# A change to a kernel

A Trainium2 kernel in Tile for eight cores. Each change is traced through the code before it is run; then its result is given, and at the end why.

## The inputs

From the reference program:

~~~python
D_MODEL = 2048
BATCH = 1
SEQ = 512
DEPTH = 1
N_MIXERS = 3
HEAD_DIM = 64
N_HEADS = D_MODEL // HEAD_DIM
N_KV = N_HEADS // 8
GQA_GROUP = N_HEADS // N_KV
Q_DIM = N_HEADS * HEAD_DIM
KV_DIM = N_KV * HEAD_DIM
ATTN_SCALE = HEAD_DIM ** -0.5
BLOCK = 128
SWA_WINDOW = 128
DIL_PATTERNS = ((128, 1), (512, 4), (2048, 16))
N_DIL = len(DIL_PATTERNS)
IDX_HEADS = 16
IDX_DIM = 64
TOPK_MAX = 256
D_FF = 256 * math.ceil(8 * D_MODEL / (3 * 256))
DEEPNORM_ALPHA = (2 * DEPTH) ** 0.25
DEEPNORM_BETA = (8 * DEPTH) ** -0.25
LN_EPS = 1e-5
A_IN = Q_DIM + 2 * KV_DIM
B_IN = N_DIL * (Q_DIM + 2 * KV_DIM)
C_SPLITS = (Q_DIM, Q_DIM + KV_DIM, Q_DIM + 2 * KV_DIM,
            Q_DIM + 2 * KV_DIM + IDX_HEADS * IDX_DIM,
            Q_DIM + 2 * KV_DIM + IDX_HEADS * IDX_DIM + IDX_DIM)
C_IN = C_SPLITS[-1] + IDX_HEADS
kernel_name = 'hybrid_swa_dilated_dsa_deepnorm'
_drawn_inputs = setup_float32
def setup_float32(seed: int = 0) -> dict:
    key = jax.random.key(0)
    ks = jax.random.split(key, 12)
    n_a, n_b, n_c = (_n_layers_of(m) for m in range(N_MIXERS))
    def nrm(k, shape, scale):
        return jax.random.normal(k, shape, jnp.float32) * scale
    out_scale = Q_DIM ** -0.5 * DEEPNORM_BETA
    return {
        'x': nrm(ks[0], (BATCH, SEQ, D_MODEL), 1.0),
        'a_w_in': nrm(ks[1], (n_a, D_MODEL, A_IN), D_MODEL ** -0.5),
        'a_sinks': nrm(ks[2], (n_a, N_HEADS), 0.5),
        'a_w_out': nrm(ks[3], (n_a, Q_DIM, D_MODEL), out_scale),
        'b_w_in': nrm(ks[4], (n_b, D_MODEL, B_IN), D_MODEL ** -0.5),
        'b_w_out': nrm(ks[5], (n_b, Q_DIM, D_MODEL), out_scale),
        'c_w_in': nrm(ks[6], (n_c, D_MODEL, C_IN), D_MODEL ** -0.5),
        'c_w_out': nrm(ks[7], (n_c, Q_DIM, D_MODEL), out_scale),
        'ln_g': 1.0 + nrm(ks[8], (DEPTH, 2, D_MODEL), 0.02),
        'ln_b': nrm(ks[9], (DEPTH, 2, D_MODEL), 0.02),
        'ffn_w_gate_up': nrm(ks[10], (DEPTH, D_MODEL, 2 * D_FF), D_MODEL ** -0.5),
        'ffn_w_down': nrm(ks[11], (DEPTH, D_FF, D_MODEL), D_FF ** -0.5 * DEEPNORM_BETA),
    }
def setup_float32(seed=0):
    import zlib
    import numpy as np
    out = dict(_drawn_inputs(seed))
    spreads = {}
    factors = {'a_sinks': 3.987}
    for name, (base, spread) in spreads.items():
        noise = np.random.default_rng([zlib.crc32(name.encode()), seed]).standard_normal(out[name].shape)
        drawn = base * np.exp(spread * noise) if base else spread * noise
        out[name] = __import__('jax').numpy.asarray(drawn.astype(out[name].dtype))
    for name, factor in factors.items():
        out[name] = (out[name] * factor).astype(out[name].dtype)
    return out
def setup_inputs():
    return {k: jnp.asarray(v).astype(jnp.bfloat16) for k, v in setup_float32(0).items()}
~~~

## The kernel

This version passes the check below.

~~~python
import numpy as np
import concourse.bass as bass
from concourse import mybir
BF = mybir.dt.bfloat16
F32 = mybir.dt.float32
A = mybir.AluOpType
F = mybir.ActivationFunctionType
AX = mybir.AxisListType
ALPHA = float(2.0 ** 0.25)
EPS = 1e-5
D = 2048
KC = 16
NQ = 4
ALL = [list(range(8))]
def input_shard_spec():
    eight = ("core_a", "core_b", "hbm")
    return {
        "a_sinks": (None, eight),
        "a_w_out": (None, None, eight),
        "ffn_w_down": (None, None, eight),
    }
def kernel(tc, ins, outs):
    with tc.manual_schedule():
        _body(tc, ins, outs)
def _body(tc, ins, outs):
    nc = tc.nc
    x, w_in, sinks = ins["x"], ins["a_w_in"], ins["a_sinks"]
    w_out, w_gu, w_dn = ins["a_w_out"], ins["ffn_w_gate_up"], ins["ffn_w_down"]
    ln_g, ln_b = ins["ln_g"], ins["ln_b"]
    out = outs[0]
    slopes_np = (2.0 ** (-8.0 * np.arange(1, 33) / 32)).astype(np.float32).reshape(8, 4)
    slopes_d = nc.inline_tensor(slopes_np, name="alibi_slopes")
    def bs(q):
        return slice(q * 128, (q + 1) * 128)
    def kp(ap):
        return ap.rearrange("(k p) c -> p k c", p=128)
    def after(inst, dep):
        tc.add_manual_dep(inst.ins, dep.ins.name, mybir.DependencyInfo(mybir.DependencyClass.Sync, mybir.DependencyReason.DATA), reason="load order")
    with (
        tc.sbuf_pool(name="w", bufs=1) as wp,
        tc.sbuf_pool(name="c", bufs=1) as cp,
        tc.sbuf_pool(name="t", bufs=2) as tp,
        tc.sbuf_pool(name="cc", bufs=1) as ccp,
        tc.psum_pool(name="ps", bufs=1) as pp,
    ):
        def ps(shape, dt, tag):
            return pp.tile(shape, dt, name="ps_" + tag, tag=tag, bufs={"tr": 2, "sc": 2, "mm": 3, "st": 1}[tag])
        oTa = ccp.tile([128, NQ * 2048], BF, name="oTa")
        oT = [oTa[:, 2048 * q:2048 * q + 2048].rearrange("p (r c f) -> p r c f", r=8, c=2) for q in range(NQ)]
        zT = ccp.tile([128, NQ, KC, 130], BF, name="zT")
        st = ccp.tile([128, 2, 8, 4], F32, name="st")
        hTa = ccp.tile([128, 40, 512], BF, name="hTa")
        hT = [hTa[:, 8 * j:8 * j + 8, :] for j in range(5)]
        x0T = hTa[:, 0:4, :].rearrange("p a (s c) -> p (a s) c", s=4)
        xaT = [None] + [hTa[:, 4 * q:4 * q + 4, :].rearrange("p a (g k t) -> p (a g) k t", g=2, t=16) for q in range(1, NQ)]
        hTt = ccp.tile([128, 8, 256], BF, name="hTt")
        st2 = ccp.tile([128, NQ, 8, 6], F32, name="st2")
        wkv = hTa[:, 36:40, :].rearrange("p a (s c) -> p (a s) c", s=4).rearrange("p (s k) c -> p s k c", k=2)
        kvx = [hTa[:, 32 + q, :].rearrange("p (r f) -> p r f", r=8) for q in range(NQ)]
        yall = [oTa[:, 2048 * t:2048 * t + 2048].rearrange("p (r f) -> p r f", r=8) for t in range(NQ)]
        shared = [oTa[:], zT[:], st[:], hTa[:], hTt[:], st2[:]]
        with tc.collective(replica_groups=ALL, shared_outs=shared, sems=31) as cc:
            sems = list(cc.sems)
            def send(dst, src, pat, kind="repeat"):
                s = sems.pop(0)
                inc = cc.remote_dma_broadcast_einops(dst, src, remote_sem=s, **{kind: pat})
                cc.wait_inc(s, inc, acquire=[dst])
            hsem, hinc, hacq = sems.pop(0), [0], []
            def hsend(dst, src):
                hinc[0] += cc.remote_dma_broadcast_einops(dst, src, remote_sem=hsem, repeat="R p f -> S p R f")
                hacq.append(dst)
            def ld(o, i, eng=None):
                return (eng or nc.sync).dma_start(out=o, in_=i)
            tpid = nc.tensor.partition_id()
            front_cm = tc.sbuf_pool(name="front", bufs=1)
            fp = front_cm.__enter__()
            wq = fp.tile([128, KC, 256], BF, name="wq")
            wo = fp.tile([128, KC, 256], BF, name="wo")
            wg = wp.tile([128, KC, 640], BF, name="wg")
            wu = wp.tile([128, KC, 640], BF, name="wu")
            wt = wp.tile([128, KC, 256], BF, name="wt")
            wuf = wu[:].rearrange("p k c -> p (k c)")
            kvr = wuf[:, 0:1024].rearrange("p (k c) -> p k c", k=2)
            kvd = wuf[:, 1024:3072].rearrange("p (s k c) -> p s k c", s=8, k=2)
            wtf = wt[:].rearrange("p k c -> p (k c)")
            x0 = wtf[:, 0:2048]
            xo = wtf[0:48, 2048:4096]
            ld(x0, x[0, 0:128, :])
            sp = nc.sync.partition_id()
            ld(kvr, w_in[0, bass.ds(sp * 256, 256), 2048:2560].rearrange("(k p) c -> p k c", p=128))
            ld(xo, x[0, 128:512, :].rearrange("(t r) f -> t r f", r=8)[:, bass.ds(sp, 1), :].rearrange("t r f -> t (r f)"))
            for i in range(4):
                ld(wq[:, 4 * i:4 * i + 4, :], kp(w_in[0, 512 * i:512 * i + 512, bass.ds(sp * 256, 256)]))
            ap_ = nc.scalar.partition_id()
            slope = cp.tile([128, 4], F32, name="slope")
            ld(slope[:], slopes_d[bass.ds(ap_, 1), :].rearrange("a h -> (a h)").partition_broadcast(128), nc.scalar)
            sk_b = cp.tile([128, 4], BF, name="sk_b")
            ld(sk_b[:], sinks[0, :].partition_broadcast(128), nc.scalar)
            warm = cp.tile([128, 512], BF, name="warm")
            nc.vector.memset(warm[:], 0.0)
            ident_b = cp.tile([128, 128], BF, name="ident_b")
            nc.vector.memset(ident_b[:], 0.0)
            nc.gpsimd.affine_select(out=ident_b[:], in_=ident_b[:], compare_op=A.not_equal, fill=1.0, base=0, pattern=[[-1, 128]], channel_multiplier=1)
            ones_b = cp.tile([128, 128], BF, name="ones_b")
            nc.vector.memset(ones_b[:], 1.0)
            mhalf = cp.tile([128, 2], F32, name="mhalf")
            nc.vector.memset(mhalf[:], -0.5)
            dm = cp.tile([128, 256], F32, name="dm")
            nc.gpsimd.iota(dm[:], pattern=[[-1, 256]], base=128, channel_multiplier=1, allow_small_or_imprecise_dtypes=True)
            nc.gpsimd.affine_select(out=dm[:], in_=dm[:], compare_op=A.is_ge, fill=1e30, base=128, pattern=[[-1, 256]], channel_multiplier=1)
            nc.gpsimd.affine_select(out=dm[:], in_=dm[:], compare_op=A.is_ge, fill=1e30, base=-1, pattern=[[1, 256]], channel_multiplier=-1)
            bias = cp.tile([128, 4, 256], F32, name="bias")
            sink = cp.tile([128, 4], F32, name="sink")
            qT = cp.tile([128, 2, 512], BF, name="qT")
            kvT = cp.tile([128, 512], BF, name="kvT")
            kT2 = cp.tile([128, 512], BF, name="kT2")
            v = cp.tile([128, NQ, 64], BF, name="v")
            def xr(q, k):
                return x0T[:, k, :] if q == 0 else xaT[q][:, :, k, :]
            def xo_view(ap, q):
                return ap if q == 0 else ap.rearrange("p (t r) -> p r t", t=16)
            qps, kps, vps, att, pts, ptp, ops, ons, ots, sps = ({} for _ in range(10))
            marks = {}
            HO = [0, 2, 1, 3]
            def qproj0():
                p = [ps([128, 128], F32, "mm") for c in range(2)]
                for k in range(KC):
                    for c in range(2):
                        nc.tensor.matmul(p[c][:], lhsT=wq[:, k, c * 128:(c + 1) * 128], rhs=xr(0, k), start=(k == 0), stop=(k == KC - 1))
                for c in range(2):
                    nc.scalar.activation(out=qT[:, c, bs(0)], in_=p[c][:], func=F.Copy, scale=-0.125)
            def qproj(q, c):
                if c == 0:
                    return
                for k in range(KC):
                    nc.tensor.matmul(xo_view(qps[q][:, c, :], q), lhsT=wq[:, k, c * 128:(c + 1) * 128], rhs=xr(q, k), start=(k == 0), stop=(k == KC - 1))
            def q_evac(q):
                nc.scalar.activation(out=qT[:, :, bs(q)], in_=qps[q][:], func=F.Copy, scale=-0.125)
            kvh = {}
            vpair = []
            half = tpid % 2
            apair = ap_ // 2
            def kvproj(q):
                p = kps[q] = ps([128, 64 if q else 128], F32, "mm")
                if q:
                    qps[q] = ps([128, 2, 128], F32, "mm")
                for k in range(KC):
                    if q:
                        nc.tensor.matmul(xo_view(qps[q][:, 0, :], q), lhsT=wq[:, k, 0:128], rhs=xr(q, k), start=(k == 0), stop=(k == KC - 1))
                    if q == 0:
                        o, r = p[:], xr(0, k)
                    else:
                        o, r = p[:].rearrange("p (t r) -> p r t", t=8), xaT[q][:, :, k, bass.ds(half * 8, 8)]
                    nc.tensor.matmul(o, lhsT=wkv[:, k // 2, k % 2, :], rhs=r, start=(k == 0), stop=(k == KC - 1))
            def kv_half(q):
                kvh[q] = tp.tile([128, 64], BF, name="kvh", bufs=4)
                marks["kvh", q] = nc.vector.tensor_copy(kvh[q][:], kps[q][:])
            def kv_send(q):
                send(kvx[q], kvh[q][:], "R p f -> S p R f")
            def kv_evac(q):
                if q == 0:
                    marks["kv0"] = nc.vector.tensor_copy(kvT[:, bs(q)], kps[q][:])
                    return
                nc.vector.tensor_copy(kvT[:, bs(q)].rearrange("p (r f) -> p r f", r=2), kvx[q][:, bass.ds(vpair[0] * 2, 2), :])
            def k_dup(q):
                if q == 0:
                    nc.scalar.copy(kT2[64:128, bs(q)], kvT[0:64, bs(q)])
                    return
                nc.scalar.copy(kT2[64:128, bs(q)].rearrange("p (r f) -> p r f", r=2), kvx[q][0:64, bass.ds(apair * 2, 2), :])
            def vtrans(q):
                vps[q] = ps([128, 64], BF, "st")
                nc.tensor.transpose(vps[q][:], kvT[64:128, bs(q)], ident_b[64:128, 64:128])
            def v_evac(q):
                nc.vector.tensor_copy(v[:, q, :], vps[q][:])
            class Att:
                pass
            def smm(n):
                a = att[n] = Att()
                a.k0 = 0 if n else 1
                a.W = (2 - a.k0) * 128
                ks = slice((n - 1 + a.k0) * 128, (n + 1) * 128)
                a.s = tp.tile([128, 4, 256], F32, name="s_sb")
                a.nm = tp.tile([128, 4], F32, name="nm")
                a.den = tp.tile([128, 4], F32, name="den")
                a.es = tp.tile([128, 4], F32, name="es")
                a.r = tp.tile([128, 4], F32, name="r")
                a.pb = tp.tile([128, 4, 256], BF, name="pb")
                a.ps = [ps([128, 2, 256], F32, "sc") for j in range(2)]
                for h in HO:
                    j = h % 2
                    nc.tensor.matmul(a.ps[j][:, h // 2, 0:a.W], lhsT=qT[64 * j:64 * j + 64, h // 2, bs(n)], rhs=(kT2 if j else kvT)[64 * j:64 * j + 64, ks], start=True, stop=True)
            def smin(n, i):
                a, h = att[n], HO[i]
                marks["min", n, i] = nc.vector.tensor_tensor_reduce(out=a.s[:, h, 0:a.W], in0=a.ps[h % 2][:, h // 2, 0:a.W], in1=bias[:, h, a.k0 * 128:256], scale=1.0,
                                               scalar=sink[:, h:h + 1], op0=A.add, op1=A.min, accum_out=a.nm[:, h:h + 1])
            def sexp(n, i):
                a, h = att[n], HO[i]
                nc.scalar.activation(out=a.pb[:, h, 0:a.W], in_=a.s[:, h, 0:a.W], func=F.Exp, scale=-1.0, bias=a.nm[:, h:h + 1], accum_out=a.den[:, h:h + 1])
            def es_sub(n):
                a = att[n]
                nc.vector.tensor_tensor(out=a.es[:], in0=a.nm[:], in1=sink[:], op=A.subtract)
            def es_exp(n):
                a = att[n]
                nc.scalar.activation(out=a.es[:], in_=a.es[:], func=F.Exp)
            def rcp(n):
                a = att[n]
                nc.vector.tensor_tensor(out=a.r[:], in0=a.den[:], in1=a.es[:], op=A.add)
                marks["rcp", n] = nc.vector.reciprocal(out=a.r[:], in_=a.r[:])
            def ptrans(n, kb):
                a = att[n]
                p = ptp[n, kb] = ps([128, 4, 128], BF, "tr")
                for h in HO:
                    nc.tensor.transpose(p[:, h, :], a.pb[:, h, (kb - a.k0) * 128:(kb - a.k0 + 1) * 128], ident_b[:])
            def pt_evac(n, kb):
                pts[n, kb] = tp.tile([128, 4, 128], BF, name=f"pt{kb}")
                (nc.scalar.copy if kb else nc.vector.tensor_copy)(pts[n, kb][:], ptp[n, kb][:])
            def pv(n):
                k0 = att[n].k0
                p = ops[n] = ps([128, 4, 64], F32, "st")
                for h in range(4):
                    for kb in range(k0, 2):
                        nc.tensor.matmul(p[:, h, :], lhsT=pts[n, kb][:, h, :], rhs=v[:, n - 1 + kb, :], start=(kb == k0), stop=(kb == 1))
            def o_norm(n):
                ons[n] = tp.tile([128, 4, 64], BF, name="on")
                nc.vector.tensor_tensor(out=ons[n][:], in0=ops[n][:], in1=att[n].r[:].unsqueeze(2).to_broadcast([128, 4, 64]), op=A.mult)
            def otrans(n):
                ots[n] = ps([128, 2, 128], BF, "st")
                for c in range(2):
                    nc.tensor.transpose(ots[n][:, c, :], ons[n][:, 2 * c:2 * c + 2, :].rearrange("p h d -> p (h d)"), ident_b[:])
            oos = {}
            def o_evac(n):
                oos[n] = tp.tile([128, 2, 128], BF, name="oo")
                marks["oo", n] = nc.scalar.copy(oos[n][:], ots[n][:])
            def o_send(n):
                send(oT[n], oos[n][:], "R p c f -> S p R c f")
            vpid = nc.vector.partition_id()
            vpair.append(vpid // 2)
            bc = cp.tile([128, NQ, 2, 128], F32, name="bc")
            ax1 = cp.tile([128, NQ, 2, 128], BF, name="ax1")
            zk = [cp.tile([128, 2, 128], BF, name=f"zk{q}") for q in range(NQ)]
            gbc = cp.tile([128, 36], F32, name="gbc")
            gba = cp.tile([128, 4], F32, name="gba")
            ops_ = {}
            def outproj(q, c):
                if c == 0:
                    ops_[q] = ps([128, 2, 128], F32, "mm")
                p = ops_[q]
                if True:
                    for k in range(KC):
                        nc.tensor.matmul(p[:, c, :], lhsT=wo[:, k, c * 128:(c + 1) * 128], rhs=oT[q][:, k // 2, k % 2, :], start=(k == 0), stop=(k == KC - 1))
            z2s = {}
            zgs = {}
            sos = {}
            def zpost(q):
                p = ops_[q]
                z = zk[q]
                if q == 0:
                    nc.vector.scalar_tensor_tensor(out=z[:], in0=x0T[:, bass.ds(vpid * 2, 2), :], scalar=ALPHA, in1=p[:], op0=A.mult, op1=A.add)
                else:
                    for c in range(2):
                        nc.vector.scalar_tensor_tensor(out=z[:, c, :].rearrange("p (t r) -> p r t", t=16), in0=xaT[q][:, :, bass.ds(vpid * 2 + c, 1), :].rearrange("p r k t -> p r (k t)"),
                                                       scalar=ALPHA, in1=p[:, c, :].rearrange("p (t r) -> p r t", t=16), op0=A.mult, op1=A.add)
                zg = tp.tile([128, 2, 128], BF, name="zg")
                for c in range(2):
                    marks["z", q] = nc.vector.tensor_scalar(out=zg[:, c, :], in0=z[:, c, :], scalar1=gbc[:, 32 + c:33 + c], scalar2=None, op0=A.mult)
                zgs[q] = zg
            def z_send(q):
                send(zT[:, q, :, 0:128].rearrange("p (r c) f -> p r c f", c=2), zgs[q][:], "R p c f -> S p R c f")
            def z_square(q):
                z = zk[q]
                z2s[q] = tp.tile([128, 2, 128], BF, name="z2")
                if q < 2:
                    nc.gpsimd.tensor_tensor(out=z2s[q][:], in0=z[:], in1=z[:], op=A.mult)
                else:
                    nc.scalar.activation(out=z2s[q][:], in_=z[:], func=F.Square)
            def stats(q):
                z, z2 = zk[q], z2s[q]
                sp_ = sps[q] = ps([128, 2], F32, "sc" if q < 2 else "mm")
                for c in range(2):
                    nc.tensor.matmul(sp_[:, 0:1], lhsT=z[:, c, :], rhs=ones_b[:, 0:1], start=(c == 0), stop=(c == 1))
                for c in range(2):
                    nc.tensor.matmul(sp_[:, 1:2], lhsT=z2[:, c, :], rhs=ones_b[:, 0:1], start=(c == 0), stop=(c == 1))
            def s_evac(q):
                if q % 2 == 0:
                    sos[q // 2] = tp.tile([128, 4], F32, name="so")
                marks["s", q] = nc.vector.tensor_copy(sos[q // 2][:, 2 * (q % 2):2 * (q % 2) + 2], sps[q][:])
            def s_send(q):
                send(st[:, q // 2], sos[q // 2][:], "R p f -> S p R f")
            dgs = {}
            def ln1(q):
                mv = tp.tile([128, 2, 2], F32, name="mv")
                nc.vector.tensor_reduce(out=mv[:], in_=st[:, q // 2].rearrange("p r (q f) -> p q f r", f=2), axis=AX.X, op=A.add)
                nc.vector.tensor_scalar(out=mv[:], in0=mv[:], scalar1=1.0 / D, scalar2=None, op0=A.mult)
                t = tp.tile([128, 2], F32, name="t1")
                nc.vector.tensor_tensor(out=t[:], in0=mv[:, :, 0], in1=mv[:, :, 0], op=A.mult)
                rs = tp.tile([128, 2], F32, name="rs1")
                nc.vector.scalar_tensor_tensor(out=rs[:], in0=mv[:, :, 1], scalar=EPS, in1=t[:], op0=A.add, op1=A.subtract)
                nc.gpsimd.tensor_tensor(out=mv[:, :, 1], in0=rs[:], in1=mhalf[:], op=A.pow)
                hi = tp.tile([128, 2, 2], BF, name="hi")
                nc.vector.tensor_copy(hi[:], mv[:])
                lo = tp.tile([128, 2, 2], F32, name="lo")
                nc.vector.tensor_tensor(out=lo[:], in0=mv[:], in1=hi[:], op=A.subtract)
                hif = tp.tile([128, 2, 2], F32, name="hif")
                nc.vector.tensor_copy(hif[:], hi[:])
                for qq in range(2):
                    dg = tp.tile([128, 2, 2, 128], BF, name="dg")
                    for a, src in enumerate((hif, lo)):
                        for i in range(2):
                            nc.vector.tensor_scalar(out=dg[:, a, i, :], in0=ident_b[:], scalar1=src[:, qq, i:i + 1], scalar2=None, op0=A.mult)
                    dgs[q + qq] = dg
            def ln1_bc(q0):
                for q in (q0, q0 + 1):
                    dg = dgs[q]
                    p = ps([128, 2, 128], F32, "tr")
                    for a in range(2):
                        nc.tensor.matmul(p[:], lhsT=ones_b[:], rhs=dg[:, a], start=(a == 0), stop=(a == 1))
                    nc.scalar.copy(bc[:, q], p[:])
            def resid(q):
                for c in range(2):
                    t2 = tp.tile([128, 128], F32, name="t2")
                    nc.gpsimd.tensor_tensor(out=t2[:], in0=zk[q][:, c, :], in1=bc[:, q, 0, :], op=A.subtract)
                    nc.gpsimd.tensor_tensor(out=t2[:], in0=t2[:], in1=bc[:, q, 1, :], op=A.mult)
                    nc.gpsimd.tensor_scalar(out=ax1[:, q, c, :], in0=t2[:], scalar1=gba[:, c:c + 1], scalar2=gba[:, 2 + c:3 + c], op0=A.mult, op1=A.add)
            csb = cp.tile([128, 12, 2], F32, name="csb")
            csrc = {}
            ups = {}
            def up(w, j, i, hf, tag, qs=(0, 1)):
                if 0 in qs:
                    ups[j, i, hf] = ps([128, 258], F32, tag)
                p = ups[j, i, hf]
                n0 = 130 if hf == 0 else 128
                for qq in qs:
                    q = hf * 2 + qq
                    N = 130 if q == 0 else 128
                    o0 = n0 if qq else 0
                    for k in range(KC):
                        nc.tensor.matmul(p[:, o0:o0 + N], lhsT=w[:, k, j * 128:(j + 1) * 128], rhs=zT[:, q, k, 0:N], start=(k == 0), stop=(k == KC - 1))
                if hf == 0:
                    csrc[2 * j + i] = p
                    return bass.AP(tensor=p[:].tensor, offset=p[:].offset, ap=[p[:].ap[0], [130, 2], [1, 128]])
                return p[:, 0:256].rearrange("p (q t) -> p q t", t=128)
            def evac(j, pg, pu, mu, rstd, hout):
                vals = []
                for i, ps_ in ((0, pg), (1, pu)):
                    p = csrc.pop(2 * j + i, None)
                    if p is not None:
                        nc.vector.tensor_scalar(out=csb[:, 2 * j + i, 0:1], in0=p[:, 128:129], scalar1=-1.0, scalar2=None, op0=A.mult)
                        nc.vector.tensor_copy(csb[:, 2 * j + i, 1:2], p[:, 129:130])
                    a = tp.tile([128, 256], F32, name=f"ev{i}")
                    av = a[:].rearrange("p (q t) -> p q t", t=128)
                    nc.vector.scalar_tensor_tensor(out=av, in0=mu, scalar=csb[:, 2 * j + i, 0:1], in1=ps_, op0=A.mult, op1=A.add)
                    nc.vector.tensor_tensor(out=av, in0=av, in1=rstd, op=A.mult)
                    vals.append(a)
                sg = tp.tile([128, 256], F32, name="sg")
                nc.scalar.activation(out=sg[:], in_=vals[0][:], func=F.Silu, bias=csb[:, 2 * j, 1:2])
                return nc.vector.scalar_tensor_tensor(out=hout, in0=vals[1][:], scalar=csb[:, 2 * j + 1, 1:2], in1=sg[:], op0=A.add, op1=A.mult)
            hjs = {}
            def evac_own(j, hf, pg, pu):
                if hf == 0:
                    hjs[j] = tp.tile([128, 512], BF, name="hj", bufs=3)
                marks["h", j] = evac(j, pg, pu, bc[:, 2 * hf:2 * hf + 2, 0, :], bc[:, 2 * hf:2 * hf + 2, 1, :], hjs[j][:, hf * 256:(hf + 1) * 256])
                if hf == 1:
                    if j < 4:
                        hsend(hT[j], hjs[j][:])
                    else:
                        send(hT[j], hjs[j][:], "R p f -> S p R f")
            def warmup(n):
                p = ps([128, 512], F32, "mm")
                for i in range(n):
                    nc.tensor.matmul(p[:], lhsT=warm[:, 0:128], rhs=warm[:], start=True, stop=True)
            warmup(5)
            for hf in range(2):
                p = ps([128, 8, 128], BF, "tr")
                for k in range(8):
                    kk = hf * 8 + k
                    nc.tensor.transpose(p[:, k, :], x0[:, kk * 128:(kk + 1) * 128], ident_b[:])
                if hf == 0:
                    nc.vector.tensor_copy(x0T[:, 0:8, :], p[:])
                else:
                    nc.scalar.copy(x0T[:, 8:16, :], p[:])
            for kk in range(2):
                for part in range(2):
                    o = kvd[:, :, kk, part * 64:part * 64 + 64].rearrange("p (g b) c -> p g b c", b=2)
                    i = kvr[:, kk, part * 256:part * 256 + 256].rearrange("p (g c) -> p g c", g=4).unsqueeze(2).to_broadcast([128, 4, 2, 64])
                    marks["kv"] = nc.vector.tensor_copy(o, i)
            send(wkv, kvd, "R p S k c -> S p R k c", kind="rearrange")
            xow = cp.tile([128, 3, 16, 16], BF, name="xow")
            p = ps([128, 16, 64], BF, "st")
            for k in range(16):
                nc.tensor.transpose(p[:, k, 0:48], xo[:, k * 128:(k + 1) * 128], ident_b[0:48, 0:48])
            for q in range(1, NQ):
                (nc.scalar.copy if q == 3 else nc.vector.tensor_copy)(xow[:, q - 1], p[:, :, 16 * q - 16:16 * q])
            xsend = lambda q: send(xaT[q].rearrange("p r k t -> p r (k t)"), xow[:, q - 1].rearrange("p k t -> p (k t)"), "R p f -> S p R f")
            xsend(1)
            nc.vector.tensor_scalar(out=sink[:], in0=sk_b[:], scalar1=-1.0, scalar2=None, op0=A.mult)
            for h in range(4):
                nc.vector.tensor_scalar(out=bias[:, h, :], in0=dm[:], scalar1=slope[:, h:h + 1], scalar2=None, op0=A.mult)
            gbr = cp.tile([36, 128], BF, name="gbr")
            ld(gbr[0:16, :], ln_g[0, 0, :].rearrange("(k p) -> k p", p=128))
            ld(gbr[16:32, :], ln_b[0, 0, :].rearrange("(k p) -> k p", p=128))
            ld(gbr[32:34, :], ln_g[0, 0, bass.ds(sp * 256, 256)].rearrange("(k p) -> k p", p=128))
            ld(gbr[34:36, :], ln_b[0, 0, bass.ds(sp * 256, 256)].rearrange("(k p) -> k p", p=128))
            def load_wo(i, dep):
                after(ld(wo[:, 4 * i:4 * i + 4, :], kp(w_out[0, 512 * i:512 * i + 512, :])), dep)
            def load_wg(i, dep):
                after(ld(wg[:, 4 * i:4 * i + 4, 0:256], kp(w_gu[0, 512 * i:512 * i + 512, bass.ds(sp * 640, 256)])), dep)
            def load_wu(i, dep):
                after(ld(wu[:, 4 * i:4 * i + 4, 0:256], kp(w_gu[0, 512 * i:512 * i + 512, bass.ds(sp * 640 + 5632, 256)])), dep)
            warmup(5)
            gbp = []
            def gb_trans():
                gbp.append(ps([128, 36], BF, "st"))
                nc.tensor.transpose(gbp[0][:], gbr[:], ident_b[0:36, 0:36])
            def gb_evac():
                nc.vector.tensor_copy(gbc[:], gbp[0][:])
                nc.vector.tensor_scalar(out=gba[:], in0=gbc[:, 32:36], scalar1=ALPHA, scalar2=None, op0=A.mult)
                nc.vector.tensor_copy(zT[:, 0, :, 128:130], gbc[:, 0:32].rearrange("p (t k) -> p k t", t=2))
            qproj0()
            kvproj(0)
            kv_evac(0)
            load_wo(0, marks["kv0"])
            load_wo(1, marks["kv0"])
            xsend(3)
            kvproj(1)
            k_dup(0)
            vtrans(0)
            qproj(1, 0)
            kv_half(1)
            smm(0)
            v_evac(0)
            kv_send(1)
            qproj(1, 1)
            smin(0, 0)
            smin(0, 1)
            load_wo(2, marks["min", 0, 1])
            sexp(0, 0)
            smin(0, 2)
            sexp(0, 1)
            smin(0, 3)
            gb_trans()
            kvproj(3)
            xsend(2)
            q_evac(1)
            kv_evac(1)
            gb_evac()
            k_dup(1)
            sexp(0, 3)
            es_sub(0)
            es_exp(0)
            sexp(0, 2)
            rcp(0)
            load_wo(3, marks["rcp", 0])
            load_wg(0, marks["rcp", 0])
            vtrans(1)
            qproj(3, 0)
            smm(1)
            v_evac(1)
            kv_half(3)
            ptrans(0, 1)
            kv_send(3)
            smin(1, 0)
            kvproj(2)
            pt_evac(0, 1)
            smin(1, 1)
            load_wg(1, marks["min", 1, 1])
            sexp(1, 0)
            smin(1, 2)
            k_dup(3)
            kv_evac(3)
            sexp(1, 1)
            smin(1, 3)
            pv(0)
            es_sub(1)
            sexp(1, 2)
            kv_half(2)
            load_wg(2, marks["kvh", 2])
            qproj(3, 1)
            o_norm(0)
            kv_send(2)
            sexp(1, 3)
            es_exp(1)
            otrans(0)
            rcp(1)
            ptrans(1, 0)
            o_evac(0)
            load_wg(3, marks["oo", 0])
            load_wu(0, marks["oo", 0])
            qproj(2, 0)
            ptrans(1, 1)
            k_dup(2)
            pt_evac(1, 0)
            o_send(0)
            qproj(2, 1)
            pt_evac(1, 1)
            kv_evac(2)
            q_evac(3)
            pv(1)
            q_evac(2)
            smm(3)
            o_norm(1)
            smin(3, 0)
            otrans(1)
            outproj(0, 0)
            o_evac(1)
            load_wu(1, marks["oo", 1])
            smin(3, 1)
            sexp(3, 0)
            o_send(1)
            smin(3, 2)
            sexp(3, 1)
            vtrans(2)
            smin(3, 3)
            outproj(0, 1)
            sexp(3, 2)
            es_sub(3)
            v_evac(2)
            es_exp(3)
            sexp(3, 3)
            smm(2)
            zpost(0)
            load_wu(2, marks["z", 0])
            load_wu(3, marks["z", 0])
            ptrans(3, 0)
            vtrans(3)
            ptrans(3, 1)
            pt_evac(3, 0)
            outproj(1, 0)
            z_send(0)
            pt_evac(3, 1)
            v_evac(3)
            z_square(0)
            smin(2, 0)
            rcp(3)
            sexp(2, 0)
            smin(2, 1)
            pv(3)
            outproj(1, 1)
            smin(2, 2)
            sexp(2, 1)
            o_norm(3)
            sexp(2, 2)
            smin(2, 3)
            otrans(3)
            zpost(1)
            up(wg, 0, 0, 0, "mm", [0])
            sexp(2, 3)
            o_evac(3)
            es_sub(2)
            o_send(3)
            es_exp(2)
            ptrans(2, 0)
            z_square(1)
            rcp(2)
            stats(0)
            ptrans(2, 1)
            pt_evac(2, 0)
            up(wu, 0, 1, 0, "sc", [0])
            z_send(1)
            pt_evac(2, 1)
            s_evac(0)
            stats(1)
            pv(2)
            s_evac(1)
            s_send(1)
            outproj(3, 0)
            o_norm(2)
            otrans(2)
            outproj(3, 1)
            o_evac(2)
            ln1(0)
            o_send(2)
            u0 = up(wu, 0, 1, 0, "sc", [1])
            zpost(3)
            z_square(3)
            g0 = up(wg, 0, 0, 0, "mm", [1])
            z_send(3)
            outproj(2, 0)
            outproj(2, 1)
            zpost(2)
            z_square(2)
            z_send(2)
            ln1_bc(0)
            evac_own(0, 0, g0, u0)
            g1 = up(wg, 1, 0, 0, "st")
            for q in (2, 3):
                stats(q)
                s_evac(q)
            s_send(3)
            u1 = up(wu, 1, 1, 0, "sc")
            ln1(2)
            evac_own(1, 0, g1, u1)
            for w, o in ((wg, 0), (wu, 5632)):
                for kh in range(2):
                    l = ld(w[:, 8 * kh:8 * kh + 8, 256:640], kp(w_gu[0, 1024 * kh:1024 * kh + 1024, bass.ds(sp * 640 + (o + 256), 384)]))
                    after(l, marks["s", 3])
            for i in range(2):
                ld(wt[:, :, 128 * i:128 * i + 128], kp(w_gu[0, :, bass.ds((sp // 2) * 128 + (5120 + 5632 * i), 128)]))
            g2 = cp.tile([128, 256], BF, name="g2")
            ld(g2[:], ln_g[0, 1, bass.ds(sp * 256, 256)].partition_broadcast(128))
            b2 = cp.tile([128, 256], BF, name="b2")
            ld(b2[:], ln_b[0, 1, bass.ds(sp * 256, 256)].partition_broadcast(128))
            for j in range(2):
                g = up(wg, j, 0, 1, "mm")
                u = up(wu, j, 1, 1, "sc")
                if j == 0:
                    ln1_bc(2)
                evac_own(j, 1, g, u)
                if j == 0:
                    thalf = ap_ % 2
                    zh0 = oTa[:, 0:KC * 130].rearrange("p (k f) -> p k f", k=KC)
                    zh = [zh0[:, :, 0:128], oTa[:, KC * 130:KC * 258].rearrange("p (k f) -> p k f", k=KC)]
                    nc.scalar.copy(zh0[:, :, 128:130], zT[:, 0, :, 128:130])
                    for qq in range(2):
                        nc.scalar.copy(zh[qq], zT[:, bass.ds(thalf * 2 + qq, 1), :, 0:128].rearrange("p q k f -> p (q k) f"))
            front_cm.__exit__(None, None, None)
            with tc.sbuf_pool(name="back", bufs=1, reuse_waits="tile") as bp:
                wd = bp.tile([128, 44, 256], BF, name="wd")
                for i in range(4):
                    l = ld(wd[:, i * 11:(i + 1) * 11, :], kp(w_dn[0, i * 1408:(i + 1) * 1408, :]))
                    after(l, marks["h", 1])
                resid(0)
                resid(1)
                def own(j):
                    for hf in range(2):
                        tag = "mm" if hf == 0 else "sc"
                        g = up(wg, j, 0, hf, tag)
                        u = up(wu, j, 1, hf, tag)
                        evac_own(j, hf, g, u)
                own(2)
                resid(2)
                resid(3)
                ht = tp.tile([128, 256], BF, name="ht")
                vhalf = vpid % 2
                pss = []
                for i in range(2):
                    p = ps([128, 258], F32, "mm")
                    for k in range(KC):
                        nc.tensor.matmul(p[:, 0:130], lhsT=wt[:, k, i * 128:(i + 1) * 128], rhs=zh0[:, k, :], start=(k == 0), stop=(k == KC - 1))
                    for k in range(KC):
                        nc.tensor.matmul(p[:, 130:258], lhsT=wt[:, k, i * 128:(i + 1) * 128], rhs=zh[1][:, k, :], start=(k == 0), stop=(k == KC - 1))
                    nc.vector.tensor_scalar(out=csb[:, 10 + i, 0:1], in0=p[:, 128:129], scalar1=-1.0, scalar2=None, op0=A.mult)
                    nc.vector.tensor_copy(csb[:, 10 + i, 1:2], p[:, 129:130])
                    pss.append(bass.AP(tensor=p[:].tensor, offset=p[:].offset, ap=[p[:].ap[0], [130, 2], [1, 128]]))
                evac(5, pss[0], pss[1], bc[:, bass.ds(vhalf * 2, 2), 0, :], bc[:, bass.ds(vhalf * 2, 2), 1, :], ht[:])
                hsend(hTt[:], ht[:])
                own(3)
                cc.wait_inc(hsem, hinc[0], acquire=hacq)
                own(4)
                epst = cp.tile([128, 1], F32, name="epst")
                nc.vector.memset(epst[:], EPS)
                nc.scalar.activation(out=epst[0:1, :], in_=epst[0:1, :], func=F.Sqrt)
                nc.vector.memset(epst[:], EPS)
                dps = {}
                def down(t, js, first, last):
                    if first:
                        dps[t] = ps([128, 256], F32, "tr" if t < 2 else "mm")
                    p = dps[t]
                    mms = []
                    for j in js:
                        if j == 5:
                            mms += [(hTt[:, 2 * i + t // 2, (t % 2) * 128:(t % 2) * 128 + 128], wd[:, 40 + i, :], p[:]) for i in range(4)]
                            mms += [(ax1[:, t, c, :], ident_b[:], p[:, c * 128:(c + 1) * 128]) for c in range(2)]
                        else:
                            mms += [(hT[j][:, r, bs(t)], wd[:, 5 * r + j, :], p[:]) for r in range(8)]
                    for i, (l_, r_, o_) in enumerate(mms):
                        nc.tensor.matmul(o_, lhsT=l_, rhs=r_, start=(first and i == 0), stop=(last and i == len(mms) - 1), skip_group_check=True)
                fin = {}
                def fin1(t):
                    s6 = tp.tile([128, 6], F32, name="s6")
                    nc.vector.bn_stats(out=s6[:], in_=dps[t][:])
                    send(st2[:, t], s6[:], "R p f -> S p R f")
                def fin2(t):
                    p = dps[t]
                    mv = tp.tile([128, 2], F32, name="mv2")
                    nc.vector.bn_aggr(out=mv[:], in_=st2[:, t].rearrange("p r f -> p (r f)"))
                    sd = tp.tile([128, 1], F32, name="sd")
                    nc.scalar.activation(out=sd[:], in_=mv[:, 1:2], func=F.Sqrt, bias=epst[:])
                    y1 = tp.tile([128, 256], F32, name="y1")
                    nc.vector.scalar_tensor_tensor(out=y1[:], in0=p[:], scalar=mv[:, 0:1], in1=g2[:], op0=A.subtract, op1=A.mult)
                    nc.vector.reciprocal(out=sd[:], in_=sd[:])
                    y2 = tp.tile([128, 256], BF, name="y2")
                    nc.vector.scalar_tensor_tensor(out=y2[:], in0=y1[:], scalar=sd[:], in1=b2[:], op0=A.mult, op1=A.add)
                    n = 32 if t == 3 else 128
                    for a in range(128 // n):
                        rows = slice(n * a, n * a + n)
                        send(yall[t][rows], y2[rows, :], "R p f -> S p R f")
                        nc.sync.dma_start(out=out[0, t * 128 + rows.start:t * 128 + rows.stop, :], in_=yall[t][rows].rearrange("p r f -> p (r f)"))
                early = [0, 1, 2, 5, 3]
                down(0, early, True, False)
                down(1, early, True, False)
                down(0, [4], False, True)
                fin1(0)
                down(1, [4], False, True)
                fin1(1)
                fin2(0)
                down(2, early + [4], True, True)
                fin2(1)
                fin1(2)
                fin2(2)
                down(3, early + [4], True, True)
                fin1(3)
                fin2(3)
~~~

## The check

Each version is built for the chip and then run in the instruction-level simulator with its race detector on. The run must end, and the outputs must be finite and agree with the reference within bounds. A version can fail by a data race, a semaphore race, a deadlock, NaN or inf, wrong values, a read of memory that it has not written, or a refusal by the build. The simulator fills memory that was never written with NaN and refuses most reads of bytes that still belong to an earlier tile. Tile gives a tile its slot at its first write; tiles of one tag take their slots in the order in which the code first writes them, while other ready work may be reordered; a deadlock over slots is found when the kernel is built.

## Change 1, to the kernel above

~~~diff
--- before.py
+++ after.py
@@ -286,7 +286,9 @@
                 marks["s", q] = nc.vector.tensor_copy(sos[q // 2][:, 2 * (q % 2):2 * (q % 2) + 2], sps[q][:])
             def s_send(q):
                 send(st[:, q // 2], sos[q // 2][:], "R p f -> S p R f")
-            dgs = {}
+            mvx = [cp.tile([128, 4, 32], BF, name=f"mvx{i}") for i in range(2)]
+            for m in mvx:
+                nc.gpsimd.memset(m[:], 0.0)
             def ln1(q):
                 mv = tp.tile([128, 2, 2], F32, name="mv")
                 nc.vector.tensor_reduce(out=mv[:], in_=st[:, q // 2].rearrange("p r (q f) -> p q f r", f=2), axis=AX.X, op=A.add)
@@ -296,25 +298,20 @@
                 rs = tp.tile([128, 2], F32, name="rs1")
                 nc.vector.scalar_tensor_tensor(out=rs[:], in0=mv[:, :, 1], scalar=EPS, in1=t[:], op0=A.add, op1=A.subtract)
                 nc.gpsimd.tensor_tensor(out=mv[:, :, 1], in0=rs[:], in1=mhalf[:], op=A.pow)
-                hi = tp.tile([128, 2, 2], BF, name="hi")
-                nc.vector.tensor_copy(hi[:], mv[:])
-                lo = tp.tile([128, 2, 2], F32, name="lo")
-                nc.vector.tensor_tensor(out=lo[:], in0=mv[:], in1=hi[:], op=A.subtract)
-                hif = tp.tile([128, 2, 2], F32, name="hif")
-                nc.vector.tensor_copy(hif[:], hi[:])
-                for qq in range(2):
-                    dg = tp.tile([128, 2, 2, 128], BF, name="dg")
-                    for a, src in enumerate((hif, lo)):
-                        for i in range(2):
-                            nc.vector.tensor_scalar(out=dg[:, a, i, :], in0=ident_b[:], scalar1=src[:, qq, i:i + 1], scalar2=None, op0=A.mult)
-                    dgs[q + qq] = dg
-            def ln1_bc(q0):
-                for q in (q0, q0 + 1):
-                    dg = dgs[q]
-                    p = ps([128, 2, 128], F32, "tr")
-                    for a in range(2):
-                        nc.tensor.matmul(p[:], lhsT=ones_b[:], rhs=dg[:, a], start=(a == 0), stop=(a == 1))
-                    nc.scalar.copy(bc[:, q], p[:])
+                mx = mvx[q // 2]
+                nc.vector.tensor_copy(mx[:, :, 0:1].rearrange("p (q f) o -> p q (f o)", q=2), mv[:])
+                nc.vector.tensor_tensor(out=mx[:, :, 1:2].rearrange("p (q f) o -> p q (f o)", q=2), in0=mv[:], in1=mx[:, :, 0:1].rearrange("p (q f) o -> p q (f o)", q=2), op=A.subtract)
+            mts = {}
+            def ln1_t(q):
+                p = ps([128, 128], BF, "tr")
+                nc.tensor.transpose(p[:], mvx[q // 2][:].rearrange("p g o -> p (g o)"), ident_b[:])
+                mts[q] = tp.tile([128, 128], BF, name="mt")
+                nc.scalar.copy(mts[q][:], p[:])
+            def ln1_bc(q):
+                p = ps([128, 4, 128], F32, "tr")
+                for g in range(4):
+                    nc.tensor.matmul(p[:, g, :], lhsT=ones_b[32 * g:32 * g + 32, :], rhs=mts[q][32 * g:32 * g + 32, :], start=True, stop=True)
+                nc.scalar.copy(bc[:, q:q + 2].rearrange("p q f t -> p (q f) t"), p[:])
             def resid(q):
                 for c in range(2):
                     t2 = tp.tile([128, 128], F32, name="t2")
@@ -417,44 +414,41 @@
                 nc.vector.tensor_copy(zT[:, 0, :, 128:130], gbc[:, 0:32].rearrange("p (t k) -> p k t", t=2))
             qproj0()
             kvproj(0)
+            xsend(3)
             kv_evac(0)
             load_wo(0, marks["kv0"])
             load_wo(1, marks["kv0"])
-            xsend(3)
             kvproj(1)
             k_dup(0)
-            vtrans(0)
+            xsend(2)
+            gb_trans()
             qproj(1, 0)
-            kv_half(1)
             smm(0)
-            v_evac(0)
-            kv_send(1)
+            gb_evac()
             qproj(1, 1)
             smin(0, 0)
             smin(0, 1)
             load_wo(2, marks["min", 0, 1])
             sexp(0, 0)
+            kv_half(1)
             smin(0, 2)
             sexp(0, 1)
+            vtrans(0)
+            kv_send(1)
+            kvproj(3)
+            v_evac(0)
+            sexp(0, 2)
             smin(0, 3)
-            gb_trans()
-            kvproj(3)
-            xsend(2)
+            es_sub(0)
+            sexp(0, 3)
+            es_exp(0)
             q_evac(1)
-            kv_evac(1)
-            gb_evac()
-            k_dup(1)
-            sexp(0, 3)
-            es_sub(0)
-            es_exp(0)
-            sexp(0, 2)
             rcp(0)
             load_wo(3, marks["rcp", 0])
             load_wg(0, marks["rcp", 0])
-            vtrans(1)
-            qproj(3, 0)
+            k_dup(1)
+            kv_evac(1)
             smm(1)
-            v_evac(1)
             kv_half(3)
             ptrans(0, 1)
             kv_send(3)
@@ -465,120 +459,124 @@
             load_wg(1, marks["min", 1, 1])
             sexp(1, 0)
             smin(1, 2)
+            sexp(1, 1)
+            smin(1, 3)
             k_dup(3)
             kv_evac(3)
-            sexp(1, 1)
-            smin(1, 3)
+            es_sub(1)
+            sexp(1, 3)
             pv(0)
-            es_sub(1)
-            sexp(1, 2)
             kv_half(2)
             load_wg(2, marks["kvh", 2])
-            qproj(3, 1)
+            qproj(2, 0)
+            qproj(3, 0)
+            qproj(2, 1)
             o_norm(0)
             kv_send(2)
-            sexp(1, 3)
+            sexp(1, 2)
             es_exp(1)
+            rcp(1)
             otrans(0)
-            rcp(1)
             ptrans(1, 0)
             o_evac(0)
             load_wg(3, marks["oo", 0])
             load_wu(0, marks["oo", 0])
-            qproj(2, 0)
             ptrans(1, 1)
+            kv_evac(2)
             k_dup(2)
             pt_evac(1, 0)
             o_send(0)
-            qproj(2, 1)
+            vtrans(1)
+            q_evac(2)
+            qproj(3, 1)
+            v_evac(1)
             pt_evac(1, 1)
-            kv_evac(2)
+            pv(1)
             q_evac(3)
-            pv(1)
-            q_evac(2)
-            smm(3)
+            smm(2)
             o_norm(1)
-            smin(3, 0)
+            smin(2, 0)
             otrans(1)
             outproj(0, 0)
             o_evac(1)
             load_wu(1, marks["oo", 1])
-            smin(3, 1)
-            sexp(3, 0)
+            smin(2, 1)
+            sexp(2, 0)
             o_send(1)
-            smin(3, 2)
-            sexp(3, 1)
+            smin(2, 2)
+            sexp(2, 1)
             vtrans(2)
-            smin(3, 3)
+            smin(2, 3)
             outproj(0, 1)
-            sexp(3, 2)
-            es_sub(3)
+            sexp(2, 2)
             v_evac(2)
-            es_exp(3)
-            sexp(3, 3)
-            smm(2)
+            es_sub(2)
+            es_exp(2)
+            sexp(2, 3)
+            smm(3)
             zpost(0)
             load_wu(2, marks["z", 0])
             load_wu(3, marks["z", 0])
+            vtrans(3)
+            ptrans(2, 0)
+            ptrans(2, 1)
+            pt_evac(2, 0)
+            outproj(1, 0)
+            z_send(0)
+            pt_evac(2, 1)
+            z_square(0)
+            smin(3, 0)
+            v_evac(3)
+            rcp(2)
+            sexp(3, 0)
+            pv(2)
+            smin(3, 1)
+            outproj(1, 1)
+            smin(3, 2)
+            sexp(3, 1)
+            o_norm(2)
+            sexp(3, 2)
+            smin(3, 3)
+            otrans(2)
+            up(wg, 0, 0, 0, "mm", [0])
+            es_sub(3)
+            o_evac(2)
+            zpost(1)
+            es_exp(3)
+            sexp(3, 3)
+            o_send(2)
+            stats(0)
+            rcp(3)
+            z_square(1)
             ptrans(3, 0)
-            vtrans(3)
             ptrans(3, 1)
             pt_evac(3, 0)
-            outproj(1, 0)
-            z_send(0)
-            pt_evac(3, 1)
-            v_evac(3)
-            z_square(0)
-            smin(2, 0)
-            rcp(3)
-            sexp(2, 0)
-            smin(2, 1)
-            pv(3)
-            outproj(1, 1)
-            smin(2, 2)
-            sexp(2, 1)
-            o_norm(3)
-            sexp(2, 2)
-            smin(2, 3)
-            otrans(3)
-            zpost(1)
-            up(wg, 0, 0, 0, "mm", [0])
-            sexp(2, 3)
-            o_evac(3)
-            es_sub(2)
-            o_send(3)
-            es_exp(2)
-            ptrans(2, 0)
-            z_square(1)
-            rcp(2)
-            stats(0)
-            ptrans(2, 1)
-            pt_evac(2, 0)
             up(wu, 0, 1, 0, "sc", [0])
             z_send(1)
-            pt_evac(2, 1)
+            pt_evac(3, 1)
             s_evac(0)
+            pv(3)
             stats(1)
-            pv(2)
+            outproj(2, 0)
             s_evac(1)
+            o_norm(3)
             s_send(1)
+            otrans(3)
+            outproj(2, 1)
+            o_evac(3)
+            o_send(3)
+            ln1(0)
+            u0 = up(wu, 0, 1, 0, "sc", [1])
+            zpost(2)
+            z_square(2)
+            g0 = up(wg, 0, 0, 0, "mm", [1])
+            z_send(2)
+            ln1_t(0)
             outproj(3, 0)
-            o_norm(2)
-            otrans(2)
             outproj(3, 1)
-            o_evac(2)
-            ln1(0)
-            o_send(2)
-            u0 = up(wu, 0, 1, 0, "sc", [1])
             zpost(3)
             z_square(3)
-            g0 = up(wg, 0, 0, 0, "mm", [1])
             z_send(3)
-            outproj(2, 0)
-            outproj(2, 1)
-            zpost(2)
-            z_square(2)
-            z_send(2)
             ln1_bc(0)
             evac_own(0, 0, g0, u0)
             g1 = up(wg, 1, 0, 0, "st")
@@ -601,6 +599,8 @@
             ld(b2[:], ln_b[0, 1, bass.ds(sp * 256, 256)].partition_broadcast(128))
             for j in range(2):
                 g = up(wg, j, 0, 1, "mm")
+                if j == 0:
+                    ln1_t(2)
                 u = up(wu, j, 1, 1, "sc")
                 if j == 0:
                     ln1_bc(2)
~~~

### Trace

1. The diff, hunk by hunk.
 - `dgs` is replaced by `mvx`, two `[128, 4, 32]` BF tiles in pool `cp`, zeroed on GpSimd.
 - `ln1` now writes hi and lo into columns 0 and 1 of each 32-wide group. The `hi`, `lo`, `hif` and `dg` tiles are removed.
 - New `ln1_t` is one PE transpose into a "tr" bank, then a ScalarE copy to `mt` (pool `tp`).
 - `ln1_bc` now makes four matmuls into one "tr" tile `[128, 4, 128]` F32, from 32-partition slices of `ones_b` and `mts[q]`, then one copy to `bc`.
 - The schedule is reordered: `xsend(3)`, `xsend(2)`, `gb_trans`, `gb_evac`, `kv_half(1)`, `vtrans` and others move, and block 2 now runs before block 3.
 - `ln1_t(2)` is inserted between the two `up` calls of `j == 0`.

2. Bytes of `mvx`. Does the transpose read unwritten columns? The input is 4 × 32 = 128 columns. The memset covers all of them, and hi and lo overwrite columns 32g and 32g+1. Every byte is written under the name `mvx`, so no NaN enters. The lo subtraction reads the hi columns just written on VectorE; Tile tracks that read-after-write and issues the wait.

3. Operands of the new `ln1` writes. The output view has a step of 32 elements; column 1 starts 2 bytes in, which is element-aligned for bf16. Merging `(f o)` joins a size-1 dim. All operands are in SBUF. Rounding: lo went to bf16 through `dg` before, and goes to bf16 through `mx` now, so precision is alike. The transpose writes a bf16 PSUM tile of 128 columns at unit step, an even count, so each pair is an aligned word.

4. Arithmetic of the broadcast. After the transpose, row 32g holds hi, row 32g+1 holds lo, and rows 32g+2 to 32g+31 hold zeros. Here g = 2·qq + f. Ones over 32 rows give hi + lo in every output partition. The copy view `p q f t -> p (q f) t` puts group g at `bc[:, q+qq, f]`: g=0 is the mean of q, g=1 its rstd, g=3 the rstd of q+1. The values are right if the writes land.

5. Space. Added: `mvx` 2 × 256 B and `mt` 2 × 256 B. Removed: `dg` 2 × 1024 B and smaller tiles. The total shrinks.

6. Slots of "mm" (three). `qproj0` takes A and B, `kvproj(0)` takes C. `kvproj(1)` takes A and B once `qproj0`'s copies have run. `kvproj(3)` takes C after `kv_evac(0)`, and A after `kv_half(1)`, which now stands later but still before `kvproj(3)`. `kvproj(2)` needs B, freed by `q_evac(1)`, and C, freed by `kv_half(3)`; both precede it. `outproj(0)`, `outproj(1)` and `up(wg, 0, 0, 0)` follow `kv_half(2)`, `q_evac(3)` and `q_evac(2)`. `outproj(2)` follows `zpost(0)`, and `outproj(3)` follows `zpost(1)`. No cycle appears.

7. Slots of "sc" (two) and "st" (one). `smm(1)`, `smm(2)` and `smm(3)` each follow the previous block's four `smin` calls. `stats(1)` follows `s_evac(0)`. In "st" the sequence is gb, v0, pv0, otrans0, v1, pv1, otrans1, v2, v3, pv2, otrans2, pv3, otrans3, `g1`, each after its reader in the text. "tr" alternates with `ln1_t(0)` and `ln1_bc(0)` after `pt_evac(3, 1)`. These orders close.

8. Is any moved read ahead of its writer? `smm(1)` follows `kv_evac(1)`, `k_dup(1)` and `q_evac(1)`. `smm(2)` follows `kv_evac(2)`, `k_dup(2)` and `q_evac(2)`. `smm(3)` reads blocks 2 and 3, both present. `pv(0)` reads only `v[:, 0]`; `pv(1)` follows `v_evac(1)`. Each `rcp(n)` follows that block's four `sexp` and its `es_exp`. `sexp(1, 3)` ahead of `sexp(1, 2)` touches separate heads. `qproj(q, 0)` returns at once, so its moves do nothing.

9. Shared buffers and semaphores. The number of `send` calls is unchanged and every core pops in the same order. Can a peer's `hsend(hT[0])` overwrite `x0T` while `zpost` still reads it? A peer sends only after `up(..., 1)` has read `zT` of q=2 and q=3. Those come from every core's `z_send(2)` and `z_send(3)`, after its `zpost` calls on the in-order VectorE. That closes.

10. PSUM in `ln1_bc`. The tile is `ps([128, 4, 128], F32, "tr")`: 4 × 128 × 4 = 2048 bytes, exactly one bank. The loop issues
 - g=0: `ones_b[0:32]`, bytes 0–511,
 - g=1: `ones_b[32:64]`, bytes 512–1023,
 - g=2: rows 64–95, bytes 1024–1535,
 - g=3: `ones_b[96:128]`, bytes 1536–2047.
 Each has K=32, so its start partition puts it in row tile 0, 32, 64 or 96. Each writes all 128 output partitions, hence all four quadrants of the same bank. Can two be in flight together? The Trainium skill, page "TensorE: Matmul & The Clock Gate", states that matmuls of distinct row groups run concurrently, about 4 ns apart. Order of completion does not separate their write streams, each 128 columns long.

11. Does disjointness of columns help? The Trainium skill, page "PSUM — Partial Sum Buffer", says different row tiles cannot access one bank at the same time, that software must synchronise them, and that two such writes into one bank × quadrant raise the collision error at four or more fp32 columns. Here there are 128 columns. So columns do not help.

12. Does Tile add a wait between them? Both are TensorE instructions, and Tile gives such a pair queue order only, with row tiles named as the exception needing one PSUM tile each. Nothing in the loop orders g=0's writes before g=1's. By contrast `smm` puts row tiles 0 and 64 in separate tiles, `a.ps[j]`, and the removed `ln1_bc` used full K=128 matmuls, all in one row tile. The conflict occurs for any two of the four matmuls, in `ln1_bc(0)` and again in `ln1_bc(2)`.

13. Weighing. Slots, bytes, values and exchange order close in steps 2 to 9. The four row-tile writes to one bank in steps 10 to 12 remain open on every schedule, first met at `ln1_bc(0)`. The forecast is a PSUM bank conflict reported as a race.

Verdict before the run: it fails with a data race (chance of passing: 14 in 100).

### Result

The version failed with a data race.

~~~text
concourse.bass_interp.WorkerRaceCondition: Worker process crashed during simulation: 1 (exit code 1), 2 (exit code 1), 5 (exit code 1), 6 (exit code 1), 8 (exit code 1)
Worker 1 raised bass_rust.PsumBankConflict: PSUM bank conflict (core 0): PE WRITE(ps_tr_990) and the earlier PE WRITE(ps_tr_990) both use PSUM bank 3, partitions 0-31, and nothing orders them: the earlier instruction is PE instruction #1042 and engine PE is only synchronized with PE instructions through #976. PSUM collision: two Tensor Engine matmuls from different row tiles (stationary operands at SBUF partitions 0 and 32, tiling mode 32x128) write the same PSUM bank quadrant (partitions 0-127 and 0-127) without ordering. The PE array runs different row tiles of one tiling mode concurrently;  [cut]
Prior Instruction I-991 :  PE Matmult wait:S[Activation_88]>=41 out=[dt.float32@ps_tr_990_set:[[512, 128], [1, 128]]] in=[dt.bfloat16@mt_946_set:[[128, 32], [1, 128]], dt.bfloat16@ones_b_152_set:[[128, 32], [1, 128]]] start_tensor_calc=True stop_tensor_calc=True tile_size=(32, 128) tile_position=(0, 0) ldweights=False  layer=timed_kernel
Current Instruction I-992 :  PE Matmult out=[dt.float32@ps_tr_990_set+128:[[512, 128], [1, 128]]] in=[dt.bfloat16@mt_946_set+4096:[[128, 32], [1, 128]], dt.bfloat16@ones_b_152_set+4096:[[128, 32], [1, 128]]] start_tensor_calc=True stop_tensor_calc=True tile_size=(32, 128) tile_position=(32, 0) ldweights=False  layer=timed_kernel
Prior Instruction Traceback:
File "kernel.py", line 24, in kernel
_body(tc, ins, outs)
File "kernel.py", line 580, in _body
ln1_bc(0)
File "kernel.py", line 313, in ln1_bc
nc.tensor.matmul(p[:, g, :], lhsT=ones_b[32 * g:32 * g + 32, :], rhs=mts[q][32 * g:32 * g + 32, :], start=True, stop=True)
Current Instruc
~~~

## Trying a fix

Steps 10 to 12 found this fault. I-991 and I-992 are g=0 and g=1 of `ln1_bc(0)`, row tiles (0, 0) and (32, 0), both writing `ps_tr_990` in bank 3. A repair needs one row tile, so masked ones with K=128 replace the 32-row slices.

~~~diff
--- before.py
+++ after.py
@@ -290,4 +290,8 @@
             for m in mvx:
                 nc.gpsimd.memset(m[:], 0.0)
+            sel = cp.tile([128, 4, 128], BF, name="sel")
+            nc.vector.memset(sel[:], 0.0)
+            for g in range(4):
+                nc.vector.memset(sel[32 * g:32 * g + 32, g, :], 1.0)
             def ln1(q):
                 mv = tp.tile([128, 2, 2], F32, name="mv")
@@ -311,5 +315,5 @@
                 p = ps([128, 4, 128], F32, "tr")
                 for g in range(4):
-                    nc.tensor.matmul(p[:, g, :], lhsT=ones_b[32 * g:32 * g + 32, :], rhs=mts[q][32 * g:32 * g + 32, :], start=True, stop=True)
+                    nc.tensor.matmul(p[:, g, :], lhsT=sel[:, g, :], rhs=mts[q][:], start=True, stop=True)
                 nc.scalar.copy(bc[:, q:q + 2].rearrange("p q f t -> p (q f) t"), p[:])
             def resid(q):
~~~

All four matmuls now use the whole array height, so queue order suffices in the shared bank. Outside its group `sel` is zero and `mts[q]` is fully written and finite, so each sum remains hi plus lo. `sel` adds 1024 bytes per partition; with `mvx` and `mt` that makes 2048, what the removed `dg` slots held. The remaining risk is a later fault in the reordered schedule that the first one hid. Chance of passing: 85 in 100.

The patched version passed the check.

The run confirms the cure under the check; no chip ran it. Four K=128 matmuls share one row tile, so queue order suffices, with no added wait. It gives up the short K=32 operands and spends 1024 bytes per partition on `sel`. "A repair needs one row tile" is false: one PSUM tile per row tile, as in `smm`, would also do, though "tr" has two slots, so g=2 would wait for a copy.

## Why change 1 failed

The deciding rule is on the Trainium skill's PSUM page: different row tiles may not write one bank at once, and software must order them. Tile gives two TensorE writes queue order only. Before the change, `lhsT=ones_b[:]` kept both matmuls of each bank in one full-height row tile.

A chip would be harmed: by the same page, such writes at four or more fp32 columns end in error 1004, and here there are 128 (not run).

The trace in hindsight. The forecast was right, and by the true cause: steps 10 to 12 decided it.

Step 7 is false where it lists "gb, v0, pv0, otrans0, v1, pv1" as the start of the sequence: the `xo` transposes take "st" before `gb_trans`, so the list lacks its first tile. The slot finding stands, because the `xow` copies precede `gb_trans`.

Recounted and true: step 2's 4 × 32 = 128 columns, step 5's 2 × 256 B for each new pair, and step 10's byte ranges. The result bears out step 13's first meeting point, `ln1_bc(0)`. The doubts on slots, reordered reads, the bf16 hi and lo, and exchange order are settled for the check by the patched version, which keeps those lines.

To carry over. When matmuls of one tiling mode take operand slices that lie in different row tiles, check that no two of those row tiles write the same PSUM bank and quadrant unless a wait or an explicit drain orders the writes; disjoint columns and issue order do not separate them. Giving each row tile its own PSUM tile is one cure, and using one row tile for all of them is another.
